# A change to a kernel

A Trainium2 kernel in raw Bass. Each change is traced through the code before it is run; then its result is given, and at the end why.

## The inputs

From the reference program:

~~~python
D_MODEL = 1024
BATCH = 1
SEQ = 256
DEPTH = 2
D_MIX = D_MODEL
GROUP_W = D_MIX // 4
ROPE_THETA = 500000.0
NORM_EPS = 1e-6
Q_BLOCK = 128
NEG = -1e30
FORCE = 1e4
F32 = jnp.float32
MLA_HEADS = 4
MLA_NOPE = 64
MLA_ROPE = 32
MLA_V = GROUP_W // MLA_HEADS
MLA_Q_RANK = 192
MLA_KV_RANK = 128
NSA_HEADS = 4
NSA_HD = GROUP_W // NSA_HEADS
NSA_ROT = NSA_HD // 4
CMP_STRIDE = 16
CMP_LEN = 2 * CMP_STRIDE
SEL_LEN = 64
SEL_TOPN = 16
WINDOW = 512
LRU_W = GROUP_W
LRU_BLOCKS = 4
LRU_BW = LRU_W // LRU_BLOCKS
LRU_C = 8.0
CONV_W = 4
SSD_HEADS = 4
SSD_HD = GROUP_W // SSD_HEADS
SSD_GROUPS = 2
SSD_STATE = 128
SSD_CHUNK = 128
SSD_DI = SSD_HEADS * SSD_HD
SSD_XBC = SSD_DI + 2 * SSD_GROUPS * SSD_STATE
MLA_COLS = MLA_Q_RANK + MLA_KV_RANK + MLA_ROPE
NSA_COLS = NSA_HEADS * NSA_HD + 6 * NSA_HD + 3 * NSA_HEADS
LRU_COLS = 2 * LRU_W
SSD_COLS = SSD_DI + SSD_XBC + SSD_HEADS
IN_COLS = MLA_COLS + NSA_COLS + LRU_COLS + SSD_COLS
D_FF = 3584
N_EXPERTS = 8
TOP_K = 2
~~~

The reference program's inputs, by name, type and shape:

~~~text
x: float32 [1, 256, 1024]
positions: int32 [256]
norm_mix: float32 [2, 1024]
w_in: float32 [2, 1024, 2544]
mla_q_norm: float32 [2, 192]
mla_w_uq: float32 [2, 192, 384]
mla_kv_norm: float32 [2, 128]
mla_w_ukv: float32 [2, 128, 512]
nsa_cmp_pe: float32 [2, 2, 32, 64]
nsa_w_cmp: float32 [2, 2, 2048, 64]
lru_conv_w: float32 [2, 4, 256]
lru_conv_b: float32 [2, 256]
lru_w_gate: float32 [2, 2, 4, 64, 64]
lru_b_gate: float32 [2, 2, 256]
lru_lambda: float32 [2, 256]
ssd_conv_w: float32 [2, 4, 768]
ssd_conv_b: float32 [2, 768]
ssd_dt_bias: float32 [2, 4]
ssd_a_log: float32 [2, 4]
ssd_d: float32 [2, 4]
group_norm: float32 [2, 4, 256]
w_out: float32 [2, 1024, 1024]
norm_ffn: float32 [2, 1024]
ffn_w_gate: float32 [1, 1024, 3584]
ffn_w_up: float32 [1, 1024, 3584]
ffn_w_down: float32 [1, 3584, 1024]
moe_router: float32 [1, 1024, 8]
moe_w_gate: float32 [1, 8, 1024, 3584]
moe_w_up: float32 [1, 8, 1024, 3584]
moe_w_down: float32 [1, 8, 3584, 1024]
norm_final: float32 [1024]
~~~

## The kernel

This version passes the check below. Parts that the changes do not touch are left out, as marked.

~~~python
from contextlib import ExitStack
import numpy as np
import concourse.bass as bass
from concourse import mybir
F32 = mybir.dt.float32
F32R = mybir.dt.float32r
I32 = mybir.dt.int32
U32 = mybir.dt.uint32
ALU = mybir.AluOpType
ACT = mybir.ActivationFunctionType
AX = mybir.AxisListType
P = 128
# ... lines 13 to 16 left out
QK = NOPE + ROPE
HD, NROT, NH = 64, 16, 4
CSTRIDE, CLEN = 16, 32
SSD_H, SSD_G = 4, 2
GW = 256
RING = 7
SLOT = 2048
FC = 512
SPLIT = 3
RW = 64
W_OUT_ORDER = (2, 3, 0, 1)
def trunk(nc, x, positions, norm_mix, w_in, mla_q_norm, mla_w_uq, mla_kv_norm, mla_w_ukv, nsa_cmp_pe,
# ... lines 29 to 31 left out
    D = x.shape[2]
    S = x.shape[1]
    L = norm_mix.shape[0]
    TB = S // P
    KT = D // P
    FF = ffn_w_gate.shape[2]
    NCH = FF // FC
    FT = FC // P
    NE = moe_w_gate.shape[1]
    NC = S // CSTRIDE - 1
    O_NSA = QR + KVR + ROPE
    O_LRU = O_NSA + NH * HD + 6 * HD + 3 * NH
# ... lines 44 to 49 left out
    UA = 512
    UB = O_LRU - UA
    UT = O_LRU + SSD_H
    MIX_SLOTS, FFN_SLOTS = 14, 6 * NCH
    assert MIX_SLOTS % RING == 0 and FFN_SLOTS % RING == 0
    BASE_MIX = [0, MIX_SLOTS + FFN_SLOTS]
    BASE_FFN = [MIX_SLOTS, 2 * MIX_SLOTS + FFN_SLOTS]
# ... lines 57 to 59 left out
    with ctx:
        def sb(name, shape, dt=F32):
            return ctx.enter_context(nc.sbuf_tensor(name, shape, dt))
        def sem(name):
            return ctx.enter_context(nc.semaphore(name))
        ring = sb("ring", [P, RING, SLOT])
        ident = sb("ident", [P, P])
        upper = sb("upper", [P, P])
        strict = sb("strict", [P, P])
        ones = sb("ones", [P, P])
# ... lines 70 to 74 left out
        prow = sb("prow", [P, L, P])
        par = sb("par", [P, L, P])
# ... lines 77 to 79 left out
        pe_row = sb("pe_row", [CLEN, L, P])
# ... lines 81 to 97 left out
        xres = sb("xres", [P, TB, D])
        hn = sb("hn", [P, TB, D])
        hT = sb("hT", [P, KT, S])
        stat = sb("stat", [P, 44])
        rstd = sb("rstd", [P, 44])
        flag = sb("flag", [P, 1])
# ... lines 104 to 117 left out
        lraw = take(4, 3 + S)
        yd = work[:, 0:TB * GW].rearrange("p (t c) -> p t c", t=TB)
        xraw = take(6, 3 + S)
# ... lines 121 to 129 left out
        sgate = take(2, FC)
        hid = take(2, FC)
# ... lines 132 to 139 left out
        hT_hi = parts("hT_hi", KT, S)
        hT_lo = parts("hT_lo", KT, S)
# ... lines 142 to 144 left out
        utok = take(TB, UT)
# ... lines 146 to 175 left out
        zs = take(TB, GW)
# ... lines 177 to 183 left out
        coef = take(8, 4)
# ... lines 185 to 190 stand in the diff
        xT_hi = parts("xT_hi", KT, P)
# ... lines 192 to 228 left out
        banks = [ctx.enter_context(nc.psum_tensor(f"bank{i}", [P, 512], F32)) for i in range(8)]
        slot_full = [sem(f"slot_full{i}") for i in range(RING)]
        x_in, prow_in, mixw_in, misc_in = sem("x_in"), sem("prow_in"), sem("mixw_in"), sem("misc_in")
        late_in = sem("late_in")
        pos_in, prow_zero, lru_w_zero = sem("pos_in"), sem("prow_zero"), sem("lru_w_zero")
        consts_ready, inv_ready = sem("consts_ready"), sem("inv_ready")
        pool_chain, dve_chain, act_chain = sem("pool_chain"), sem("dve_chain"), sem("act_chain")
        for_dve, dve_took = sem("for_dve"), sem("dve_took")
        for_act, act_took = sem("for_act"), sem("act_took")
        lam_args, lam_logs, half_b_ready = sem("lam_args"), sem("lam_logs"), sem("half_b_ready")
        rope_args, trig_ready = sem("rope_args"), sem("trig_ready")
        ms_ready, rstd_ready = sem("ms_ready"), sem("rstd_ready")
        hn_ready, proj_done, res_ready = sem("hn_ready"), sem("proj_done"), sem("res_ready")
# ... lines 242 to 246 left out
        lru_conv, ssd_conv = sem("lru_conv"), sem("ssd_conv")
# ... lines 248 to 254 stand in the diff
        sel_ready, ranks_done, steer_ready = sem("sel_ready"), sem("ranks_done"), sem("steer_ready")
# ... lines 256 to 264 left out
        half_added, raw_turned = sem("half_added"), sem("raw_turned")
# ... lines 266 to 269 left out
        PR, n = {}, 0
        for name, rows in (("mix", 8), ("ffn", 8), ("grp", 8), ("lcw", 8), ("lcb", 2), ("lbg", 4), ("lam", 2),
                           ("scw", 24), ("scb", 6), ("kvn", 1), ("qn", 2)):
# ... lines 273 to 305 left out
        filled_by = [[], []]
        mark = {}
        block = ctx.enter_context(nc.Block())
        @block.tensor
        def _(pe):
            gave = [0, 0]
            def bank(who):
                k = gave[who]
                gave[who] += 1
                if k >= 4:
                    pe.wait_ge((dve_took, act_took)[who], k - 3)
                return banks[4 * who + k % 4]
            given = [0, 0]
            def give(mm, who):
                given[who] += 1
# ... lines 321 to 346 stand in the diff
                pe.matmul(o, x_hi, w, start=start, stop=False)
                return pe.matmul(o, x_lo, w, start=False, stop=False)
            def parts_of(u0, base, at, low):
# ... lines 350 to 353 left out
# ... lines 354 to 361 stand in the diff
                        w = parts_of(u0, base, at, low).rearrange("p (k n) -> p k n", k=4)
# ... lines 363 to 368 stand in the diff
                    mm.then_inc(units_used, 1)
                def down(c, h):
# ... lines 371 to 388 stand in the diff
                    for i in range(n):
                        v = (c * n + i) % 2
                        pe.wait_ge(hid_ready, s0 + (c * n + i + 1))
# ... lines 392 to 417 left out
# ... lines 418 to 437 stand in the diff
                                    give(mm, 1)
                        mm.then_inc(units_used, 1)
# ... lines 440 to 476 left out
                def up_project():
                    pe.wait_ge(cT_ready, l + 1)
                    pe.wait_ge(mixw_in, 64 * (l + 1))
                    for tb in range(TB):
# ... lines 481 to 486 left out
                        give(pe.matmul(b[:, :], ckvT[:, tb * P:(tb + 1) * P], w_ukv[:, :], start=True, stop=True), 1)
                    mark["qkv", l] = gave[1]
# ... lines 489 to 494 stand in the diff
# ... lines 495 to 497 left out
                for hp in range(2):
                    b = bank(1)
                    for i in range(2):
                        c0 = O_NSA + (2 * hp + i) * HD
# ... lines 502 to 685 left out
                def project_output(i):
                    if i == 0:
# ... lines 688 to 704 stand in the diff
# ... lines 705 to 707 left out
# ... lines 708 to 722 stand in the diff
                                          ident[:, :])
# ... lines 724 to 741 left out
            pe.matmul(banks[3][:, 0:NE], ones[:, :], sel[:, 1, :], start=False, stop=True)\
# ... lines 743 to 749 stand in the diff
# ... lines 750 to 821 left out
        def _(sp):
# ... lines 823 to 850 left out
            def expert_loads(e, j, lo, hi):
                for at in range(lo, hi):
                    first_down = AT["down", 0]
                    if at != first_down:
                        sp.wait_ge(lo_ready, j * FFN_SLOTS
                                   + (BASE_FFN[1] + at - RING + (2 if at == first_down - 1 else 1)))
# ... lines 857 to 879 stand in the diff
                ffn_load(ffn_w_gate[0], ffn_w_up[0], ffn_w_down[0], at, BASE_FFN[0] + at)
            mixer_loads(1)
            for at in range(RING):
                wait_free(BASE_FFN[1] + at)
# ... lines 884 to 899 left out
        def _(pool):
            chain = [0]
            def link(ins):
                chain[0] += 1
                ins.then_inc(pool_chain, 1)
                pool.wait_ge(pool_chain, chain[0])
            pool.dma_start(pos_i[:, :], positions.rearrange("(t p) -> p t", p=P),
                           allow_slow_non_contiguous=True).then_inc(pos_in, 16)
            def mixer_weights(l):
                pool.dma_start(w_uq[:, :, :], mla_w_uq[l].rearrange("(i p) n -> p i n", p=96)).then_inc(mixw_in, 16)
                pool.dma_start(w_ukv[:, :], mla_w_ukv[l]).then_inc(mixw_in, 16)
# ... lines 911 to 927 stand in the diff
                                    pattern=[[1, P]], channel_multiplier=-1))
            link(pool.affine_select(out=cbias[:, P:2 * P], in_=cbias[:, P:2 * P], compare_op=ALU.is_ge, fill=NEG,
                                    base=0, pattern=[[-1, P]], channel_multiplier=1))
            for tb in range(TB):
                for m, fill in ((cmask, 0.0), (cmbias, NEG)):
                    link(pool.affine_select(out=m[:, tb, :], in_=m[:, tb, :], compare_op=ALU.is_ge, fill=fill,
                                            base=tb * P - (CLEN - 1), pattern=[[-CSTRIDE, NC]],
# ... lines 935 to 947 left out
            for l in range(L):
# ... lines 949 to 968 left out
                if l == 0:
                    pool.wait_ge(*filled_by[0][mark["cmp", 0] - 1])
                    mixer_weights(1)
# ... lines 972 to 978 stand in the diff
# ... lines 979 to 999 left out
        def _(act):
            chain = [0]
            took = [0]
            def link(ins):
                chain[0] += 1
                ins.then_inc(act_chain, 1)
                act.wait_ge(act_chain, chain[0])
            def filled():
                b = banks[4 + took[0] % 4]
                act.wait_ge(*filled_by[1][took[0]])
                took[0] += 1
                return b
            squares = [0]
            def mean_square(dst_set, i, src, n, to):
                if squares[0]:
                    act.wait_ge(ms_ready, squares[0])
# ... lines 1016 to 1021 stand in the diff
                fills[p % RING] += 16 * dmas
                act.wait_ge(slot_full[p % RING], fills[p % RING])
                if p >= SPLIT:
# ... lines 1025 to 1035 stand in the diff
                    i = (base + at) % RING
                    landed[i] += 16
                    if at < ahead:
                        return
                    act.wait_ge(slot_full[i], fill0 + (filled0[i] + landed[i]))
                    act.wait_ge(units_used, u0 + (at - SPLIT + 1))
                    act.activation(w_hi[:, (base + at) % SPLIT, :], ring[:, i, :], ACT.Copy).then_inc(hi_ready, 1)
# ... lines 1043 to 1047 left out
                for c in range(NCH):
# ... lines 1049 to 1053 left out
                    if c >= 1:
# ... lines 1055 to 1063 stand in the diff
                split(at_down(NCH - 1, 0))
                turned(NCH - 1)
                split(at_down(NCH - 1, 1))
            for l in range(L):
# ... lines 1068 to 1089 stand in the diff
                    act.activation(trig[:, :, :, :], rr[:, :, :, :], ACT.Sin).then_inc(trig_ready, 1)
                    act.wait_ge(lam_args, 1)
# ... lines 1092 to 1103 stand in the diff
                    mean_square(5 * l + 1, tb, utok[:, tb, 0:QR], QR, junk[:, 0, 0:QR])
                    mean_square(5 * l + 1, 2 + tb, utok[:, tb, QR:QR + KVR], KVR, junk[:, 1, 0:KVR])
# ... lines 1106 to 1203 left out
                for i, q in enumerate(W_OUT_ORDER):
# ... lines 1205 to 1208 left out
                    else:
                        act.wait_ge(dve_took, mark["yT", l, 2 if q == 3 else q])
                    act.activation(yT_hi[:, 2 * q:2 * q + 2, :], yT[:, 2 * q:2 * q + 2, :], ACT.Copy)\
                        .then_inc(yT_hi_ready, 1)
# ... lines 1213 to 1218 stand in the diff
                    if l == 1 and tb == 0:
# ... lines 1220 to 1224 left out
                if l == 1:
                    split(p + 15)
# ... lines 1227 to 1234 stand in the diff
            act.wait_ge(route_diff, 1)
            act.activation(topw[:, 1, :], topw[:, 0, :], ACT.Exp).then_inc(route_exp, 1)
            PER_JOB = 16 * FFN_SLOTS // RING
            def weighted_output(u0, jobs_before):
                act.wait_ge(units_used, u0)
# ... lines 1240 to 1279 left out
        def _(dve):
            chain = [0]
            took = [0]
            def link(ins):
                chain[0] += 1
                ins.then_inc(dve_chain, 1)
# ... lines 1286 to 1292 stand in the diff
                b = banks[took[0] % 4]
                dve.wait_ge(*filled_by[0][took[0]])
                took[0] += 1
                return b
            def take_bank(ins):
                ins.then_inc(dve_took, 1)
                dve.wait_ge(dve_took, took[0])
            dve.memset(prow[:, :, :], 0.0).then_inc(prow_zero, 1)
            dve.memset(lru_w[:, :, :, :, :], 0.0).then_inc(lru_w_zero, 1)
            def rope_start():
                dve.wait_ge(inv_ready, ROPE // 2)
                dve.wait_ge(pos_in, 16)
                link(dve.tensor_copy(pos_f[:, :], pos_i[:, :]))
                for tb in range(TB):
                    link(dve.tensor_scalar(ang[:, tb, :], inv[:, :], pos_f[:, tb:tb + 1], None, ALU.mult))
                TURN = 2 * np.pi
                MAGIC = 1.5 * 2.0 ** 23
                PARTS = [6.28125, 1.93500518798828125e-3]
                PARTS.append(TURN - sum(PARTS))
                for i in range(2):
                    link(dve.tensor_scalar(rk[:, i, :, :], ang[:, :, :], 1 / TURN, 0.25 * i, ALU.mult, ALU.add))
                    link(dve.tensor_scalar(rk[:, i, :, :], rk[:, i, :, :], MAGIC, None, ALU.add))
                    link(dve.tensor_scalar(rk[:, i, :, :], rk[:, i, :, :], -MAGIC, None, ALU.add))
                    src = ang
                    for part in PARTS:
                        s_ = src[:, :, :] if src is ang else rr[:, i, :, :]
                        link(dve.scalar_tensor_tensor(out=rr[:, i, :, :], in0=rk[:, i, :, :], scalar=-part, in1=s_,
                                                      op0=ALU.mult, op1=ALU.add))
                        src = rr
                link(dve.tensor_scalar(rr[:, 1, :, :], rr[:, 1, :, :], np.pi / 2, None, ALU.add))
                signal(dve.tensor_scalar(rr[:, :, :, :], rr[:, :, :, :], -3.1415925, 3.1415925, ALU.max, ALU.min),
                       "rope", rope_args)
# ... lines 1325 to 1327 left out
            def lam_start():
                lam = par[:, :, PR["lam"]:PR["lam"] + 2]
                link(dve.tensor_scalar(lru_t[:, :, 5, :], lam, -1.0, None, ALU.mult))
# ... lines 1331 to 1355 stand in the diff
                r = [rt[:, i, 0:n].rearrange(f"p ({names}) -> p {names}", **dict(zip("bc", shape[2:])))
# ... lines 1357 to 1361 left out
            def split(p, n=512):
                dve.wait_ge(hi_ready, p + 1)
                hi = w_hi[:, p % SPLIT, :].bitcast(F32).rearrange("p (k n) -> p k n", k=4)
# ... lines 1365 to 1382 stand in the diff
                        return
                    dve.wait_ge(hi_ready, u0 + (at + 1))
                    v = (base + at) % SPLIT
                    dve.tensor_tensor(w_lo[:, v, :], ring[:, (base + at) % RING, :], w_hi[:, v, :].bitcast(F32),
                                      ALU.subtract).then_inc(lo_ready, 1)
                def turned(c):
                    for i in range(n):
                        v = (c * n + i) % 2
                        dve.wait_ge(hidT_hi_ready, s0 + (c * n + i + 1))
                        dve.tensor_tensor(hidT_lo[:, v, :], banks[2 + v][:, :], hidT_hi[:, v, :].bitcast(F32),
                                          ALU.subtract).then_inc(hidT_lo_ready, 1)
# ... lines 1394 to 1403 stand in the diff
# ... lines 1404 to 1420 left out
            for l in range(L):
# ... lines 1422 to 1444 stand in the diff
                    link(dve.tensor_scalar(w_, e_, 1.0, None, ALU.add))
# ... lines 1446 to 1469 left out
                for tb in range(TB):
# ... lines 1471 to 1476 left out
# ... lines 1477 to 1485 stand in the diff
# ... lines 1486 to 1490 left out
                gain = par[0:96, l, PR["qn"]:PR["qn"] + 2].unsqueeze(2).broadcast_to([96, 2, S])
# ... lines 1492 to 1494 left out
                take_bank(dve.tensor_scalar(ckvT[:, :], b[:, 0:S], pcol(l, "kvn"), None, ALU.mult))
# ... lines 1496 to 1500 left out
                def conv(dst, raw, w, bias_, n, lo, hi):
# ... lines 1502 to 1510 left out
# ... lines 1511 to 1516 stand in the diff
# ... lines 1517 to 1519 left out
                kpe = utok[:, :, QR + KVR:QR + KVR + ROPE].unsqueeze(2).broadcast_to([P, TB, MLA_H, ROPE])
# ... lines 1521 to 1530 stand in the diff
                    pos = pe_t[:, l, 16 * i:16 * i + 16].unsqueeze(2).broadcast_to([P, 16, NC])
# ... lines 1532 to 1745 left out
                if l == 1:
# ... lines 1747 to 1752 left out
# ... lines 1753 to 1772 stand in the diff
# ... lines 1773 to 1776 left out
                dve.tensor_tensor(row_to[:, :], slotv[:, 0:1], spare_part[:, :], ALU.subtract).then_inc(to_ready, 1)
# ... lines 1778 to 1787 left out
                signal(dve.tensor_scalar(hn[:, tb, :], xres[:, tb, :], r, None, ALU.mult), "hn", hn_ready)
# ... lines 1789 to 1963 left out
~~~

## The check

Each version is built for the chip and then run in the instruction-level simulator with its race detector on. The run must end, and the outputs must be finite and agree with the reference within bounds. A version can fail by a data race, a semaphore race, a deadlock, NaN or inf, wrong values, a read of memory that it has not written, or a refusal by the build. The simulator fills memory that was never written with NaN and refuses most reads of bytes that still belong to an earlier tile. The race detector takes semaphore waits and drains, with what follows from them, as order. Queue order serves between TensorE's matmuls and transposes, except in the row-tile case below; on another engine it does not order a compute instruction's write after an earlier compute instruction's read, whatever the distance. It also counts as data races, when nothing orders them, two engines on one PSUM bank and 32-partition quadrant, reads included; two matmuls from different row tiles of one tiling mode into one bank and quadrant; and two Pool instructions in which different Q7 cores both read or both write the same 16 partitions, the cores being counted from each operand's start partition. A wait on an engine's compute instruction covers its earlier compute instructions. Most reads of SBUF or PSUM bytes last written under another tensor's name are refused, padding included.

## Change 1, to the kernel above

~~~diff
--- before.py
+++ after.py
@@ -185,6 +185,8 @@
         lth = hn[:, 0, :].rearrange("p (i t) -> p i t", i=4)
         lt1, lt2 = (hn[:, 1, i * 2 * S:(i + 1) * 2 * S].rearrange("p (i t) -> p i t", i=2) for i in range(2))
         lrstd = lt2[:, 0, :]
+        rdiag = hn[:, 0, 0:TB * P].rearrange("p (t q) -> p t q", t=TB)
+        rrow = lt2[:, 0, :]
         la, ld, lb, lgate = (hT[:, 2 * i:2 * i + 2, :] for i in range(4))
         yT = hT
         used[0] = in_scratch
@@ -248,7 +250,7 @@
         lru_vec, lru_act, ssd_vec, ssd_act = sem("lru_vec"), sem("lru_act"), sem("ssd_vec"), sem("ssd_act")
         dec_ready = sem("dec_ready")
         hi_ready, lo_ready, units_used = sem("hi_ready"), sem("lo_ready"), sem("units_used")
-        hT_hi_ready, hT_lo_ready = sem("hT_hi_ready"), sem("hT_lo_ready")
+        hT_hi_ready, ident_ready, rdiag_ready = sem("hT_hi_ready"), sem("ident_ready"), sem("rdiag_ready")
         silu_done, hid_ready, hidT_done = sem("silu_done"), sem("hid_ready"), sem("hidT_done")
         hidT_hi_ready, hidT_lo_ready = sem("hidT_hi_ready"), sem("hidT_lo_ready")
         route_logits, route_diff, route_exp = sem("route_logits"), sem("route_diff"), sem("route_exp")
@@ -321,26 +323,40 @@
                 s = (for_dve, for_act)[who]
                 filled_by[who].append((s, given[who]))
                 mm.then_inc(s, 1)
-            def turn_normed(norm):
+            def turn_half(norm, b, tb, g):
+                for k in range(2):
+                    mm = pe.transpose(b[:, (2 * k + tb) * P:(2 * k + tb + 1) * P],
+                                      xres[:, tb, (2 * g + k) * P:(2 * g + k + 1) * P], ident[:, :])
+                if tb == TB - 1:
+                    give(mm, 0)
+            def turn_sums(norm):
+                mark["raw", norm] = gave[0]
                 b = [bank(0) for _ in range(4)]
                 for tb in range(TB):
-                    pe.wait_ge(hn_ready, TB * norm + tb + 1)
-                    for g in range(4):
-                        for k in range(2):
-                            mm = pe.transpose(b[g][:, (2 * k + tb) * P:(2 * k + tb + 1) * P],
-                                              hn[:, tb, (2 * g + k) * P:(2 * g + k + 1) * P], ident[:, :])
-                        if tb == TB - 1:
-                            give(mm, 0)
-                            mark["turned", norm, g] = gave[0] - 3 + g
+                    for h in range(2):
+                        pe.wait_ge(half_added, 4 * (norm - 1) + 2 * tb + h + 1)
+                        for g in (2 * h, 2 * h + 1):
+                            turn_half(norm, b[g], tb, g)
+            pe.wait_ge(ident_ready, 1)
+            pe.wait_ge(x_in, 16 * TB)
+            b_par = bank(0)
+            mark["raw", 0] = gave[0]
+            b_x = [bank(0) for _ in range(3)]
+            for g in range(3):
+                turn_half(0, b_x[g], 0, g)
             pe.wait_ge(consts_ready, 1)
             pe.wait_ge(prow_in, 16 * N_PROW)
-            b = bank(0)
             for l in range(L):
-                pe.transpose(b[:, l * P:(l + 1) * P], prow[:, l, :], ident[:, :])
+                pe.transpose(b_par[:, l * P:(l + 1) * P], prow[:, l, :], ident[:, :])
             for l in range(L):
-                mm = pe.transpose(b[:, 2 * P + l * CLEN:2 * P + (l + 1) * CLEN], pe_row[:, l, :],
+                mm = pe.transpose(b_par[:, 2 * P + l * CLEN:2 * P + (l + 1) * CLEN], pe_row[:, l, :],
                                   ident[0:CLEN, 0:CLEN])
             give(mm, 0)
+            for g in range(3):
+                turn_half(0, b_x[g], 1, g)
+            b_x = bank(0)
+            for tb in range(TB):
+                turn_half(0, b_x, tb, 3)
             def products3(o, x_hi, x_lo, w, start, stop, low):
                 if low:
                     return pe.matmul(o, x_hi, w, start=False, stop=stop)
@@ -354,8 +370,6 @@
                 return (w_lo if low else w_hi)[:, (base + at) % SPLIT, :]
             def ffn(n, base, x_hi, x_lo, u0, s0, more=None, first=False):
                 def project(bank0, c, h, at):
-                    if n == TB and bank0 == 0 and c == 0:
-                        pe.wait_ge(hT_lo_ready, 4 + 2 * h + 2)
                     if first and bank0 == 0 and c == 0:
                         pe.wait_ge(x0_lo, h + 1)
                     for low in (False, True):
@@ -363,6 +377,8 @@
                         for i in range(n):
                             for k in range(4):
                                 t = slice(i * P, (i + 1) * P)
+                                if n == TB and bank0 == 0 and c == 0 and i == 0 and k % 2 == 0 and not low:
+                                    pe.wait_ge(dve_took, mark["raw", 1] + 2 * h + k // 2 + 1)
                                 mm = products3(banks[bank0 + (c * n + i) % 2][:, :], x_hi[:, 4 * h + k, t],
                                                x_lo[:, 4 * h + k, t], w[:, k, :], h == 0 and k == 0,
                                                h == 1 and k == 3, low)
@@ -371,18 +387,18 @@
                     if h == 0:
                         pe.wait_ge(hidT_lo_ready, s0 + n * (c + 1))
                     last = c == NCH - 1 and h == 1
-                    order = [(i, low) for i in range(n) for low in (False, True)] if last else \
-                        [(i, low) for low in (False, True) for i in range(n)]
-                    for i, low in order:
+                    order = [(i, low, (half,)) for i in range(n) for half in range(2) for low in (False, True)] if last \
+                        else [(i, low, (0, 1)) for low in (False, True) for i in range(n)]
+                    for i, low, halves in order:
                         w = parts_of(u0, base, at_down(c, h), low).rearrange("p (f n) -> p f n", f=2)
                         v = (c * n + i) % 2
-                        for half in range(2):
+                        for half in halves:
                             for f in range(2):
                                 t = slice((2 * h + f) * P, (2 * h + f + 1) * P)
                                 mm = products3(banks[4 + 2 * i + half][:, :], hidT_hi[:, v, t],
                                                hidT_lo[:, v, t], w[:, f, half * 512:(half + 1) * 512],
                                                c == 0 and h == 0 and f == 0, last and f == 1, low)
-                        if last and low and i < n - 1:
+                        if n == TB and last and low and (i, halves) != (n - 1, (1,)):
                             mm.then_inc(proj_done, 1)
                     mm.then_inc(units_used, 1)
                 def turn_hid(c):
@@ -418,20 +434,21 @@
                 down(NCH - 1, 0)
                 down(NCH - 1, 1)
             for l in range(L):
-                turn_normed(2 * l)
+                if l > 0:
+                    turn_sums(2 * l)
                 p = BASE_MIX[l]
                 (qtok, kcat, vtok, xb, xbc, qT, kT, nqT, kvcT, ksT, kwT, kcT, vc, nacs, cin, xtok, xdt, dec1,
                  dec0) = mix_bufs[l]
                 def by_token(p, n, first):
                     b = [bank(1), bank(1)]
                     for h in range(2):
-                        if first:
-                            pe.wait_ge(hT_lo_ready, 8 * l + 2 * h + 2)
                         for low in (False, True):
                             w = parts_of(p, p, h, low).rearrange("p (k n) -> p k n", k=4)
                             for tb in range(TB):
                                 t = slice(tb * P, (tb + 1) * P)
                                 for k in range(4):
+                                    if first and tb == 0 and k % 2 == 0 and not low:
+                                        pe.wait_ge(dve_took, mark["raw", 2 * l] + 2 * h + k // 2 + 1)
                                     mm = products3(b[tb][:, 0:n], hT_hi[:, 4 * h + k, t], hT_lo[:, 4 * h + k, t],
                                                    w[:, k, 0:n], h == 0 and k == 0, h == 1 and k == 3, low)
                                 if h == 1 and low and tb == 0:
@@ -489,6 +506,11 @@
                 by_token(p, UA, True)
                 by_token(p + 2, UB + SSD_H, False)
                 mark["u", l] = gave[1]
+                pe.wait_ge(rdiag_ready, l + 1)
+                b = bank(0)
+                for tb in range(TB):
+                    mm = pe.matmul(b[:, tb * P:(tb + 1) * P], ones[:, :], rdiag[:, tb, :], start=True, stop=True)
+                give(mm, 0)
                 by_channel(p + 4, 0)
                 by_channel(p + 6, 1, between=turn_latents)
                 mark["D", l] = gave[1]
@@ -688,17 +710,17 @@
                         pe.wait_ge(act_took, gave[1])
                     pe.wait_ge(yT_lo_ready, 4 * l + i + 1)
                     last = i == 3
-                    order = [(tb, low) for tb in range(TB) for low in (False, True)] if last else \
-                        [(tb, low) for low in (False, True) for tb in range(TB)]
-                    for tb, low in order:
+                    order = [(tb, low, (half,)) for tb in range(TB) for half in range(2) for low in (False, True)] \
+                        if last else [(tb, low, (0, 1)) for low in (False, True) for tb in range(TB)]
+                    for tb, low, halves in order:
                         w = parts_of(p, p, i, low).rearrange("p (k n) -> p k n", k=2)
-                        for half in range(2):
+                        for half in halves:
                             for k in range(2):
                                 kk, t = 2 * W_OUT_ORDER[i] + k, slice(tb * P, (tb + 1) * P)
                                 mm = products3(banks[4 + 2 * tb + half][:, :], yT_hi[:, kk, t], yT_lo[:, kk, t],
                                                w[:, k, half * 512:(half + 1) * 512], i == 0 and k == 0,
                                                last and k == 1, low)
-                        if last and low and tb == 0:
+                        if last and low and (tb, halves) != (TB - 1, (1,)):
                             mm.then_inc(proj_done, 1)
                     mm.then_inc(units_used, 1)
                 turn_output(2)
@@ -708,15 +730,14 @@
                 for i in range(1, 4):
                     project_output(i)
                 if l == 0:
-                    turn_normed(2 * l + 1)
+                    turn_sums(2 * l + 1)
                 pe.wait_ge(act_took, gave[1])
                 pe.wait_ge(dve_took, gave[0])
                 if l == 0:
                     ffn(TB, BASE_FFN[0], hT_hi, hT_lo, BASE_FFN[0], 0)
-                    pe.wait_ge(res_ready, 4)
             for tb in range(TB):
                 for h in range(2):
-                    pe.wait_ge(half_added, 2 * tb + h + 1)
+                    pe.wait_ge(half_added, 8 + 2 * tb + h + 1)
                     for i in range(4):
                         d = 4 * h + i
                         mm = pe.transpose(banks[2 * tb + h][:, i * P:(i + 1) * P], xres[:, tb, d * P:(d + 1) * P],
@@ -743,7 +764,7 @@
                 .then_inc(ranks_done, 1)
             fill_time(1)
             pe.wait_ge(pick0_ready, 1)
-            pe.wait_ge(hn_ready, TB * 2 * L)
+            pe.wait_ge(hn_ready, TB)
             for d in range(KT):
                 for tb in range(TB):
                     mm = pe.matmul(banks[6 + d // 4][:, (d % 4) * P:(d % 4 + 1) * P], hn[:, tb, d * P:(d + 1) * P],
@@ -857,23 +878,6 @@
                     ffn_load(moe_w_gate[0, e], moe_w_up[0, e], moe_w_down[0, e], at, BASE_FFN[1] + at)
             for tb in range(TB):
                 sp.dma_start(xres[:, tb, :], x[0, tb * P:(tb + 1) * P, :]).then_inc(x_in, 16)
-            def rows(name, src, n, cols=P):
-                r0 = PR[name]
-                sp.dma_start(prow[r0:r0 + n, :, 0:cols], src).then_inc(prow_in, 16)
-            sp.wait_ge(prow_zero, 1)
-            rows("mix", norm_mix.rearrange("l (a b) -> a l b", b=P), 8)
-            rows("ffn", norm_ffn.rearrange("l (a b) -> a l b", b=P), 8)
-            rows("grp", group_norm.rearrange("l g (a b) -> (g a) l b", b=P), 8)
-            rows("lcw", lru_conv_w.rearrange("l g (a b) -> (g a) l b", b=P), 8)
-            rows("lcb", lru_conv_b.rearrange("l (a b) -> a l b", b=P), 2)
-            rows("lbg", lru_b_gate.rearrange("l g (a b) -> (g a) l b", b=P), 4)
-            rows("lam", lru_lambda.rearrange("l (a b) -> a l b", b=P), 2)
-            rows("scw", ssd_conv_w.rearrange("l g (a b) -> (g a) l b", b=P), 24)
-            rows("scb", ssd_conv_b.rearrange("l (a b) -> a l b", b=P), 6)
-            rows("kvn", mla_kv_norm.rearrange("l (a b) -> a l b", b=P), 1)
-            rows("qn", mla_q_norm.rearrange("l (a b) -> a l b", b=96), 2, 96)
-            sp.dma_start(pe_row[:, :, :].rearrange("r l (i d) -> r (l i) d", i=2),
-                         nsa_cmp_pe.rearrange("l i r d -> r (l i) d")).then_inc(prow_in, 16)
             mixer_loads(0)
             for at in range(FFN_SLOTS):
                 wait_free(BASE_FFN[0] + at)
@@ -911,17 +915,17 @@
                 for i in range(2):
                     pool.dma_start(w_cmp[i * HD:(i + 1) * HD, :, :],
                                    nsa_w_cmp[l, i].rearrange("(j d) e -> d j e", d=HD)).then_inc(mixw_in, 16)
+            link(pool.memset(ident[:, :], 0.0))
+            pool.affine_select(out=ident[:, :], in_=ident[:, :], compare_op=ALU.not_equal, fill=1.0, base=0,
+                               pattern=[[-1, P]], channel_multiplier=1).then_inc(ident_ready, 1)
             inv_freq = np.float32(ROPE_THETA) ** (-np.arange(0, ROPE, 2, dtype=np.float32) / np.float32(ROPE))
             for i in range(16):
                 pool.memset(inv[:, i:i + 1], float(inv_freq[i])).then_inc(inv_ready, 1)
             link(pool.memset(ones[:, :], 1.0))
-            link(pool.memset(ident[:, :], 0.0))
             link(pool.memset(cbias[:, :], 0.0))
             link(pool.memset(cmask[:, :, :], 1.0))
             link(pool.memset(cmbias[:, :, :], 0.0))
             link(pool.memset(minus_half[:, :], -0.5))
-            link(pool.affine_select(out=ident[:, :], in_=ident[:, :], compare_op=ALU.not_equal, fill=1.0, base=0,
-                                    pattern=[[-1, P]], channel_multiplier=1))
             link(pool.affine_select(out=upper[:, :], in_=ones[:, :], compare_op=ALU.is_ge, fill=0.0, base=0,
                                     pattern=[[1, P]], channel_multiplier=-1))
             link(pool.affine_select(out=strict[:, :], in_=ones[:, :], compare_op=ALU.is_ge, fill=0.0, base=-1,
@@ -972,7 +976,7 @@
                 roots(1, 0, False)
                 roots(1, 1)
             for tb in range(TB):
-                pool.wait_ge(hn_ready, TB * (2 * L - 1) + tb + 1)
+                pool.wait_ge(hn_ready, tb + 1)
                 pool.dma_start(normed_rows[tb * P:(tb + 1) * P, :], hn[:, tb, :]).then_inc(hn_stored, 16)
             for r0, tb in ((0, 0), (P, 1), (S, 0)):
                 pool.dma_start(sum_rows[r0:r0 + P, :], xres[:, tb, :]).then_inc(sums_stored, 16)
@@ -1016,6 +1020,23 @@
                 squares[0] += 1
                 act.activation(to, src, ACT.Square, scale=float(n) ** -0.5,
                                accum_out=stat[:, 4 * dst_set + i:4 * dst_set + i + 1]).then_inc(ms_ready, 1)
+            def rows(name, src, n, cols=P):
+                r0 = PR[name]
+                act.dma_start(prow[r0:r0 + n, :, 0:cols], src).then_inc(prow_in, 16)
+            act.wait_ge(prow_zero, 1)
+            rows("mix", norm_mix.rearrange("l (a b) -> a l b", b=P), 8)
+            rows("ffn", norm_ffn.rearrange("l (a b) -> a l b", b=P), 8)
+            rows("grp", group_norm.rearrange("l g (a b) -> (g a) l b", b=P), 8)
+            rows("lcw", lru_conv_w.rearrange("l g (a b) -> (g a) l b", b=P), 8)
+            rows("lcb", lru_conv_b.rearrange("l (a b) -> a l b", b=P), 2)
+            rows("lbg", lru_b_gate.rearrange("l g (a b) -> (g a) l b", b=P), 4)
+            rows("lam", lru_lambda.rearrange("l (a b) -> a l b", b=P), 2)
+            rows("scw", ssd_conv_w.rearrange("l g (a b) -> (g a) l b", b=P), 24)
+            rows("scb", ssd_conv_b.rearrange("l (a b) -> a l b", b=P), 6)
+            rows("kvn", mla_kv_norm.rearrange("l (a b) -> a l b", b=P), 1)
+            rows("qn", mla_q_norm.rearrange("l (a b) -> a l b", b=96), 2, 96)
+            act.dma_start(pe_row[:, :, :].rearrange("r l (i d) -> r (l i) d", i=2),
+                         nsa_cmp_pe.rearrange("l i r d -> r (l i) d")).then_inc(prow_in, 16)
             act.wait_ge(x_in, 16 * TB)
             fills = [0] * RING
             def split(p, dmas=1, n=512):
@@ -1025,11 +1046,16 @@
                     act.wait_ge(units_used, p - SPLIT + 1)
                 dst = w_hi[:, p % SPLIT, :].rearrange("p (k n) -> p k n", k=4)
                 act.activation(dst[:, :, 0:n], slot_k(p)[:, :, 0:n], ACT.Copy).then_inc(hi_ready, 1)
-            def split_input(norm):
+            def split_turned(norm):
+                l, which = divmod(norm, 2)
+                c0 = PR["ffn" if which else "mix"]
                 for g in range(4):
-                    act.wait_ge(dve_took, mark["turned", norm, g])
-                    act.activation(hT_hi[:, 2 * g:2 * g + 2, :], hT[:, 2 * g:2 * g + 2, :], ACT.Copy)\
-                        .then_inc(hT_hi_ready, 1)
+                    n = mark["raw", norm] + g
+                    act.wait_ge(*filled_by[0][n])
+                    for k in range(2):
+                        hi = act.activation(hT_hi[:, 2 * g + k, :], banks[n % 4][:, k * S:(k + 1) * S], ACT.Copy,
+                                            scale=par[:, l, c0 + 2 * g + k:c0 + 2 * g + k + 1])
+                    hi.then_inc(hT_hi_ready, 1)
             def ffn(n, base, u0, s0, fill0, filled0, ahead, more=None):
                 landed = [0] * RING
                 def split(at):
@@ -1055,9 +1081,15 @@
                         turned(c - 1)
                     split(at_up(c, 1))
                     act.wait_ge(units_used, u0 + (at_gate(c, 1) + 1))
+                    if c == 0 and n == TB:
+                        act.wait_ge(rstd_ready, 7)
                     for i in range(n):
                         v = (c * n + i) % 2
-                        act.activation(sgate[:, v, :], banks[v][:, :], ACT.Silu).then_inc(silu_done, 1)
+                        if n == TB:
+                            act.activation(sgate[:, v, :], banks[v][:, :], ACT.Silu, scale=rstd[:, 16 + i:17 + i])\
+                                .then_inc(silu_done, 1)
+                        else:
+                            act.activation(sgate[:, v, :], banks[v][:, :], ACT.Silu).then_inc(silu_done, 1)
                     if c >= 1:
                         split(at_down(c - 1, 0))
                         split(at_down(c - 1, 1))
@@ -1068,22 +1100,20 @@
                 p = BASE_MIX[l]
                 (qtok, kcat, vtok, xb, xbc, qT, kT, nqT, kvcT, ksT, kwT, kcT, vc, nacs, cin, xtok, xdt, dec1,
                  dec0) = mix_bufs[l]
-                if l > 0:
-                    split(p)
-                for tb in range(TB):
-                    if l > 0:
-                        act.wait_ge(res_ready, 2 + tb + 1)
-                    mean_square(5 * l, tb, xres[:, tb, :], D, hn[:, tb, :])
                 if l == 0:
                     for tb in range(TB):
-                        act.wait_ge(rstd_ready, tb + 1)
-                        act.activation(hn[:, tb, :], xres[:, tb, :], ACT.Copy, scale=rstd[:, tb:tb + 1])\
-                            .then_inc(hn_ready, 1)
+                        mean_square(0, tb, xres[:, tb, :], D, hn[:, tb, :])
                     split(p)
-                    split_input(0)
-                split(p + 1)
-                if l > 0:
-                    split_input(2 * l)
+                    act.wait_ge(dve_took, 1)
+                    split_turned(0)
+                    split(p + 1)
+                else:
+                    split(p)
+                    split(p + 1)
+                    split_turned(2 * l)
+                    for tb in range(TB):
+                        act.wait_ge(res_ready, 2 + tb + 1)
+                        mean_square(5 * l, tb, xres[:, tb, :], D, hn[:, tb, :])
                 split(p + 2, 2, UB + SSD_H)
                 if l == 0:
                     act.wait_ge(rope_args, 1)
@@ -1092,12 +1122,14 @@
                     act.activation(lru_t[:, :, 1, :], lru_t[:, :, 0, :], ACT.Exp).then_inc(lam_logs, 1)
                     act.wait_ge(lam_logs, 1)
                     act.activation(lru_t[:, :, 3, :], lru_t[:, :, 1, :], ACT.Ln, bias=1.0).then_inc(lam_logs, 1)
+                act.wait_ge(rstd_ready, 7 * l + 2)
                 for unit, n in ((0, UA), (1, UB + SSD_H)):
                     split(p + 3 + 2 * unit, 1 if unit else 2, 512 if unit else UB + SSD_H)
                     split(p + 4 + 2 * unit)
                     for tb in range(TB):
                         b = filled()
-                        act.activation(utok[:, tb, unit * UA:unit * UA + n], b[:, 0:n], ACT.Copy)\
+                        act.activation(utok[:, tb, unit * UA:unit * UA + n], b[:, 0:n], ACT.Copy,
+                                       scale=rstd[:, 20 * l + tb:20 * l + tb + 1])\
                             .then_inc(act_took, 1)
                 act.wait_ge(act_took, took[0])
                 for tb in range(TB):
@@ -1213,6 +1245,9 @@
                 split(p + 13)
                 filled0 = list(fills)
                 split(p + 14)
+                if l == 0:
+                    split(p + 15)
+                    split_turned(1)
                 for tb in range(TB):
                     act.wait_ge(res_ready, 4 * l + tb + 1)
                     mean_square(5 * l + 4, tb, xres[:, tb, :], D, hn[:, tb, :])
@@ -1227,8 +1262,6 @@
                     split(p + 16)
                     fills[:] = filled0
                 if l == 0:
-                    split(p + 15)
-                    split_input(1)
                     split(p + 16)
                     ffn(TB, BASE_FFN[0], BASE_FFN[0], 0, 0, filled0, 3)
                     fills[:] = [n + 16 * FFN_SLOTS // RING for n in filled0]
@@ -1286,7 +1319,7 @@
                 dve.wait_ge(dve_chain, chain[0])
             counts = {}
             def signal(ins, name, s):
-                counts[name] = counts.get(name, TB if name == "hn" else 0) + 1
+                counts[name] = counts.get(name, 0) + 1
                 ins.then_inc(s, 1)
                 dve.wait_ge(s, counts[name])
             def filled():
@@ -1331,25 +1364,18 @@
                 signal(dve.tensor_tensor(lru_t[:, :, 0, :], lru_t[:, :, 5, :], lam, ALU.min), "lam", lam_args)
                 signal(dve.tensor_scalar(half_b[:, :, :], par[:, :, PR["lbg"]:PR["lbg"] + 4], 0.5, None, ALU.mult),
                        "half_b", half_b_ready)
-            def normed(l2, turn_set):
-                for tb in range(TB if l2 else 0):
-                    dve.wait_ge(rstd_ready, 7 * (l2 // 2) + 5 * (l2 % 2) + tb + 1)
-                    signal(dve.tensor_scalar(hn[:, tb, :], xres[:, tb, :],
-                                             rstd[:, 4 * turn_set + tb:4 * turn_set + tb + 1], None, ALU.mult),
-                           "hn", hn_ready)
-                l, which = divmod(l2, 2)
+            def split_turned(norm):
+                l, which = divmod(norm, 2)
                 c0 = PR["ffn" if which else "mix"]
-                for g in range(6):
-                    if g < 4:
-                        b = filled()
-                        gain = par[:, l, c0 + 2 * g:c0 + 2 * g + 2].unsqueeze(2).broadcast_to([P, 2, S])
-                        take_bank(dve.tensor_tensor(hT[:, 2 * g:2 * g + 2, :],
-                                                    b[:, :].rearrange("p (k t) -> p k t", k=2), gain, ALU.mult))
-                    if g >= 2 and l2 < 3:
-                        dve.wait_ge(hT_hi_ready, 4 * l2 + g - 1)
-                        at = slice(2 * (g - 2), 2 * (g - 1))
-                        dve.tensor_tensor(hT_lo[:, at, :], hT[:, at, :], hT_hi[:, at, :].bitcast(F32), ALU.subtract)\
-                            .then_inc(hT_lo_ready, 1)
+                for g in range(4):
+                    b = filled()
+                    dve.wait_ge(hT_hi_ready, 4 * norm + g + 1)
+                    for k in range(2):
+                        at = 2 * g + k
+                        lo = dve.scalar_tensor_tensor(out=hT_lo[:, at, :], in0=b[:, k * S:(k + 1) * S],
+                                                      scalar=par[:, l, c0 + at:c0 + at + 1],
+                                                      in1=hT_hi[:, at, :].bitcast(F32), op0=ALU.mult, op1=ALU.subtract)
+                    take_bank(lo)
             def rope(v, cos, sin, shape):
                 n = int(np.prod(shape[1:]))
                 names = " ".join("abc"[:len(shape) - 1])
@@ -1365,18 +1391,16 @@
                 dst = w_lo[:, p % SPLIT, :].rearrange("p (k n) -> p k n", k=4)
                 dve.tensor_tensor(dst[:, :, 0:n], slot_k(p)[:, :, 0:n], hi[:, :, 0:n], ALU.subtract)\
                     .then_inc(lo_ready, 1)
-            def add_sums(tb, by_half=False):
-                for half in range(2):
-                    r = xres[:, tb, half * 512:(half + 1) * 512]
-                    ins = dve.tensor_tensor(r, r, banks[4 + 2 * tb + half][:, :], ALU.add)
-                    if by_half:
-                        signal(ins, "half", half_added)
-                    if half == 1:
-                        if by_half:
-                            ins = dve.tensor_copy(flag[:, 0:1], ones[:, 0:1])
-                        signal(ins, "res", res_ready)
-                    elif not by_half:
-                        link(ins)
+            def add_sums(stage, unit):
+                for tb in range(TB):
+                    for half in range(2):
+                        if (tb, half) == (TB - 1, 1):
+                            dve.wait_ge(units_used, unit + 1)
+                        else:
+                            dve.wait_ge(proj_done, 3 * stage + 2 * tb + half + 1)
+                        r = xres[:, tb, half * 512:(half + 1) * 512]
+                        signal(dve.tensor_tensor(r, r, banks[4 + 2 * tb + half][:, :], ALU.add), "half", half_added)
+                    signal(dve.tensor_copy(flag[:, 0:1], ones[:, 0:1]), "res", res_ready)
             def ffn(n, base, u0, s0, ahead, more=None):
                 def split(at):
                     if at < ahead:
@@ -1394,10 +1418,17 @@
                 def hidden(c):
                     dve.wait_ge(units_used, u0 + (at_up(c, 1) + 1))
                     dve.wait_ge(silu_done, s0 + n * (c + 1))
+                    if c == 0 and n == TB:
+                        dve.wait_ge(rstd_ready, 7)
                     for i in range(n):
                         v = (c * n + i) % 2
-                        dve.tensor_tensor(hid[:, v, :], sgate[:, v, :], banks[2 + v][:, :], ALU.mult)\
-                            .then_inc(hid_ready, 1)
+                        if n == TB:
+                            dve.scalar_tensor_tensor(out=hid[:, v, :], in0=banks[2 + v][:, :],
+                                                     scalar=rstd[:, 16 + i:17 + i], in1=sgate[:, v, :],
+                                                     op0=ALU.mult, op1=ALU.mult).then_inc(hid_ready, 1)
+                        else:
+                            dve.tensor_tensor(hid[:, v, :], sgate[:, v, :], banks[2 + v][:, :], ALU.mult)\
+                                .then_inc(hid_ready, 1)
                 for c in range(NCH):
                     split(at_gate(c, 0))
                     split(at_gate(c, 1))
@@ -1422,23 +1453,30 @@
                 p = BASE_MIX[l]
                 (qtok, kcat, vtok, xb, xbc, qT, kT, nqT, kvcT, ksT, kwT, kcT, vc, nacs, cin, xtok, xdt, dec1,
                  dec0) = mix_bufs[l]
+                split_turned(2 * l)
+                if l == 0:
+                    split(p)
+                split(p + 1)
                 link(dve.memset(lraw[:, 0:2, 0:3], 0.0))
                 link(dve.memset(xraw[:, :, 0:3], 0.0))
+                if l == 0:
+                    lam_start()
+                    rope_start()
+                split(p + 2, UB + SSD_H)
+                dve.wait_ge(rstd_ready, 7 * l + 2)
+                for tb in range(TB):
+                    ins = dve.tensor_scalar(rdiag[:, tb, :], ident[:, :], rstd[:, 20 * l + tb:20 * l + tb + 1], None,
+                                            ALU.mult)
+                    if tb == 0:
+                        link(ins)
+                    else:
+                        signal(ins, "rdiag", rdiag_ready)
                 if l > 0:
-                    split(p)
                     dve.wait_ge(late_in, 16 * 2)
                     link(dve.memset(router[:, KT * NE:RW + (KT - 1) * NE], 0.0))
                     gain = par[:, 1, PR["ffn"]:PR["ffn"] + KT].unsqueeze(2).broadcast_to([P, KT, NE])
                     folded = router[:, 0:KT * NE].rearrange("p (k e) -> p k e", k=KT)
                     signal(dve.tensor_tensor(folded, folded, gain, ALU.mult), "router", router_ready)
-                normed(2 * l, 5 * l)
-                if l == 0:
-                    split(p)
-                split(p + 1)
-                if l == 0:
-                    lam_start()
-                    rope_start()
-                split(p + 2, UB + SSD_H)
                 if l == 0:
                     dve.wait_ge(lam_logs, 2)
                     e_, w_, lg, d_, t_ = (lru_t[:, :, i, :] for i in (1, 2, 3, 4, 5))
@@ -1477,9 +1515,11 @@
                     else:
                         signal(ins, "cn", cn_ready)
                 split(p + 8)
+                b = filled()
+                take_bank(dve.tensor_copy(rrow[:, :], b[:, 0:S]))
                 for i in range(4):
                     b = filled()
-                    take_bank(dve.tensor_copy(lraw[:, i, 3:3 + S], b[:, 0:S]))
+                    take_bank(dve.tensor_tensor(lraw[:, i, 3:3 + S], b[:, 0:S], rrow[:, :], ALU.mult))
                 cosn, sinn = trig[:, 1, :, 0:16:2], trig[:, 0, :, 0:16:2]
                 def rope_nsa(c0, n, step):
                     v = utok[:, :, c0:c0 + n * step].rearrange("p t (h d) -> p t h d", h=n)
@@ -1511,6 +1551,8 @@
                     return ins
                 dve.wait_ge(act_took, mark["D", l])
                 signal(conv(xb, lraw, "lcw", "lcb", 2, 0, 2), "lru_conv", lru_conv)
+                link(dve.tensor_tensor(xraw[:, 0:4, 3:3 + S], xraw[:, 0:4, 3:3 + S],
+                                       rrow.unsqueeze(1).broadcast_to([P, 4, S]), ALU.mult))
                 link(conv(xbc, xraw, "scw", "scb", 6, 0, 3))
                 dve.wait_ge(act_took, mark["qkv", l])
                 sh = [P, TB, MLA_H, ROPE // 2]
@@ -1521,10 +1563,11 @@
                 signal(dve.tensor_copy(kcat[:, :, :, NOPE:QK], kpe), "qk_roped", qk_roped)
                 for i in range(2):
                     b = filled()
-                    take_bank(dve.tensor_copy(xraw[:, 4 + i, 3:3 + S], b[:, 0:S]))
+                    take_bank(dve.tensor_tensor(xraw[:, 4 + i, 3:3 + S], b[:, 0:S], rrow[:, :], ALU.mult))
                 for tb in range(TB):
                     b = filled()
-                    take_bank(dve.tensor_copy(zs[:, tb, :], b[:, 0:GW]))
+                    take_bank(dve.tensor_scalar(zs[:, tb, :], b[:, 0:GW], rstd[:, 20 * l + tb:20 * l + tb + 1], None,
+                                                ALU.mult))
                 dve.wait_ge(act_took, mark["nsa", l])
                 for i in range(2):
                     src = kvcT[:, 16 * i:16 * i + 16 * NC].rearrange("p (n j) -> p j n", j=16)
@@ -1753,20 +1796,14 @@
                     link(dve.memset(tokv[:, :, 2:3], 1.0))
                     link(dve.tensor_copy(slot_w[:, :], slotv[:, 1:2]))
                     dve.tensor_copy(row_to[:, :], spare_row[:, :]).then_inc(to_ready, 1)
-                dve.wait_ge(proj_done, 2 * l + 1)
-                add_sums(0, l == 1)
-                dve.wait_ge(units_used, p + 14)
-                add_sums(1, l == 1)
+                add_sums(2 * l, p + 13)
                 if l == 0:
-                    normed(2 * l + 1, 5 * l + 4)
-                if l == 0:
+                    split_turned(1)
                     split(p + 15)
                     split(p + 16)
                     ffn(TB, BASE_FFN[0], BASE_FFN[0], 0, 3)
-                    dve.wait_ge(proj_done, 2)
-                    add_sums(0)
-                    dve.wait_ge(units_used, BASE_FFN[0] + FFN_SLOTS)
-                    add_sums(1)
+                    split(BASE_MIX[1])
+                    add_sums(1, BASE_FFN[0] + FFN_SLOTS - 1)
             def rows_to(jobs_before):
                 dve.wait_ge(y_added, jobs_before * 16)
                 dve.wait_ge(slotv_took, jobs_before)
~~~

### Trace

1. The hunks in order.
- Views: `rdiag` is hn[:,0,0:256] and `rrow` is lt2[:,0,:], that is hn[:,1,512:768].
- Semaphores: `hT_lo_ready` goes; `ident_ready` and `rdiag_ready` come.
- PE start: raw xres is transposed (`turn_half`, `turn_sums`); `b_par` and `b_x` are taken with `bank(0)`.
- PE ffn, `by_token`, `project_output`: waits move to `dve_took`; the last unit runs bank by bank with three `proj_done` per stage.
- PE mixer: a new `bank(0)` and matmul `ones` x `rdiag`, before `by_channel(p + 4, 0)`.
- PE tail: `half_added` offset 8, `hn_ready` TB.
- SP to ACT: the prow loads move. Pool: ident is built first.
- ACT: `split_turned` reads PSUM with the gain; rstd moves to utok, Silu and the mean-square order.
- DVE: `split_turned`, `add_sums(stage, unit)`, `rdiag`, a new `rrow` fill, and rstd on lraw, xraw, zs, hid.

2. Start of PE. `bank(0)` calls: b_par k=0, three b_x k=1..3, `mark["raw", 0]` = 1, then the fourth group k=4. The last waits `dve_took` >= k-3 = 1, the parameter bank. Gives go par, g0, g1, g2, g3, matching DVE fills 0..4. ACT reads `banks[n % 4]` with n = 1..4, so banks 1, 2, 3, 0. These agree with the PE banks. `act.wait_ge(dve_took, 1)` covers par before its use as a scale.

3. Do ACT and DVE collide on one bank in `split_turned`? ACT waits `filled_by[0][n]`; DVE waits `hT_hi_ready, 4 * norm + g + 1`, incremented on ACT's second read. ACT's reads therefore end before DVE's begin, and the bank is released by DVE's `take_bank(lo)`. One PSUM operand per DVE instruction is legal. PE's wait `mark["raw", 2 * l] + 2 * h + k // 2 + 1` is 2 for h=0, k=0 and 5 for h=1, k=2: groups 0 and 3. This closes.

4. `half_added` and `proj_done`. Stages 0, 1, 2 give half counts 1..4, 5..8, 9..12. `turn_sums(1)` waits 1..4, `turn_sums(2)` waits 5..8, the tail 9..12. `proj_done` gives three per stage; DVE waits 3*stage+1, +2, +3 for the first three banks and `units_used` for the fourth. The removed `res_ready, 4` wait protected banks 4..7; `turn_sums(2)` reaches half 8 before `by_token` writes them. Counts agree.

5. Banks 0..3 after the FFN: `bank(0)` counts only `dve_took`, while Silu and `hidT_hi` read those banks on ACT. DVE waits `silu_done` and `hidT_hi_ready` before its `add_sums`, and PE waits `half_added` 5 before the first transpose. That orders it.

6. The new bank in the mixer, layer 0. `rdiag` takes k=5, bank 1, waiting `dve_took` >= 2. It becomes DVE fill 5, the `rrow` fill.
Next is `by_channel(p + 4, 0)`. DVE takes its result as four separate fills (`for i in range(4): b = filled()` into lraw), so four `bank(0)` calls, k=6, 7, 8, 9. Their waits are `dve_took` >= 3, 4, 5, 6. The first three are met by par and the four groups (count 5). The value 6 needs fill 5, `rrow`, to be taken. Bank 1 of k=9 is indeed the bank that holds rdiag's product.

7. When does DVE take `rrow`? The printed order is:
`split(p + 8)`, then `b = filled()`, then `take_bank(dve.tensor_copy(rrow[:, :], b[:, 0:S]))`.
So DVE passes `split(p + 8)` first. It opens with `dve.wait_ge(hi_ready, p + 1)`, here base+9 increments.
Those come from ACT's `split`, one per unit, in order. ACT's split of unit 8 waits `act.wait_ge(units_used, p - SPLIT + 1)`; with SPLIT = 3 and layer 0's base 0 that is `units_used` >= 6: units 0..5 all consumed by PE.

8. Does unit 5 finish without bank k=9? Units 4 and 5 are what `by_channel(p + 4, 0)` reads: a slot is 2048 = 4 k-tiles x 512 columns, and D has 8 k-tiles, so the two units are the two halves of the contraction for all 512 columns. The body of `by_channel` is left out, but each of the four 128-column channels needs the k-tiles of unit 5. Whatever its loop order, unit 5 cannot be finished before the fourth channel's bank is obtained. The following `by_channel(p + 6, 1)` confirms that p+4 and p+5 belong to this call.

9. Could a different earlier take raise `dve_took` to 6? DVE fills are taken in order: 0 par, 1..4 groups in `split_turned(0)`, 5 `rrow`. The latents (`turn_latents`) are turned during p+6, after `by_channel(p + 4, 0)`, and cannot be fill 5. No other `bank(0)` give is printed between the groups and rdiag, and the shown DVE order puts `rrow` after `split(p + 8)`.
The cycle is: PE holds at `dve_took` >= 6; DVE holds in `split(p + 8)` at `hi_ready` >= 9; ACT holds at `units_used` >= 6; PE alone can increment that. If ACT stops earlier it makes no difference.

10. Was the count harmless before? Old fills were par 0, groups 1..4, lraw 5..8. The last lraw bank k=8 waited `dve_took` >= 5, reached in `normed` before `split(p + 8)`. The added fill pushes k from 8 to 9, past what DVE can free by then. So the old count had no bank to spare, and the finding is not an artefact of misreading the order.

11. Remaining places. `rdiag` overwrites hn after `rstd_ready` 2, which follows the mean squares; PE reads it after `rdiag_ready`. ident reaches DVE through PE's `ident_ready` wait and the fills. `rrow` lies in lt2, whose other uses are left out, so a clash there stays open. xraw[0:4] is scaled after `act_took` reaches `mark["D", l]`. utok, lraw, zs, hid and Silu all receive rstd once. `hn_ready` counts from 0 with only the tail's signals printed. The moved prow DMAs wait `prow_zero` on ACT. DVE's early `split(BASE_MIX[1])` needs ACT's split after its ffn, which does not depend on `add_sums(1)`. None of these closes a second cycle.

12. Weighing. The bank cycle in layer 0's mixer depends on no timing: three engines wait on each other on every schedule, before any output exists. The possible overlap of `rrow` with unseen LRU code would come later and is uncertain. The forecast is a deadlock, met at the fourth bank of `by_channel(p + 4, 0)`.

Verdict before the run: it deadlocks (chance of passing: 5 in 100).

### Result

The version deadlocked.

~~~text
DeadlockException: Deadlock detected!
simulate(): machine quiescent with 19 timeline(s) still parked — deadlock:
  core 0 I-201: parked on SemWait { wait: SyncWait { sync_type: semaphore, id: 121, ant_name: Some("dve_took"), wait_mode: sem_ge_imm, wait_value: Some(6), wait_reg: None }, receive_overhead_ns: 12 }
  core 0 I-6269: parked on SemWait { wait: SyncWait { sync_type: semaphore, id: 156, ant_name: Some("lo_ready"), wait_mode: sem_ge_imm, wait_value: Some(8), wait_reg: None }, receive_overhead_ns: 0 }
  core 0 I-7155: parked on SemWait { wait: SyncWait { sync_type: semaphore, id: 129, ant_name: Some("ms_ready"), wait_mode: sem_ge_imm, wait_value: Some(8), wait_reg: None }, receive_overhead_ns: 35 }
  core 0 I-7368: parked on SemWait { wait: SyncWait { sync_type: semaphore, id: 157, ant_name: Some("units_used"), wait_mode: sem_ge_imm, wait_value: Some(5), wait_reg: None }, receive_overhead_ns: 8 }
[cut]
~~~

## Trying a fix

Steps 6 to 9 found this: PE's `dve_took` 6 is the fourth `by_channel(p + 4, 0)` bank. `units_used` 5 matches ACT's split of unit 7, one earlier than step 7 assumed. The `rrow` product must precede unit 3, and its take DVE's later splits.

~~~diff
--- before.py
+++ after.py
@@ -505,11 +505,11 @@
                     mark["qkv", l] = gave[1]
                 by_token(p, UA, True)
+                pe.wait_ge(rdiag_ready, l + 1)
+                b = bank(0)
+                for tb in range(TB):
+                    mm = pe.matmul(b[:, tb * P:(tb + 1) * P], ones[:, :], rdiag[:, tb, :], start=True, stop=True)
+                give(mm, 0)
                 by_token(p + 2, UB + SSD_H, False)
                 mark["u", l] = gave[1]
-                pe.wait_ge(rdiag_ready, l + 1)
-                b = bank(0)
-                for tb in range(TB):
-                    mm = pe.matmul(b[:, tb * P:(tb + 1) * P], ones[:, :], rdiag[:, tb, :], start=True, stop=True)
-                give(mm, 0)
                 by_channel(p + 4, 0)
                 by_channel(p + 6, 1, between=turn_latents)
@@ -1472,4 +1472,6 @@
                     else:
                         signal(ins, "rdiag", rdiag_ready)
+                b = filled()
+                take_bank(dve.tensor_copy(rrow[:, :], b[:, 0:S]))
                 if l > 0:
                     dve.wait_ge(late_in, 16 * 2)
@@ -1516,6 +1518,4 @@
                         signal(ins, "cn", cn_ready)
                 split(p + 8)
-                b = filled()
-                take_bank(dve.tensor_copy(rrow[:, :], b[:, 0:S]))
                 for i in range(4):
                     b = filled()
~~~

DVE has split units p to p+2 before it waits for `rrow`, and PE needs only p and p+1 to reach that product. `dve_took` then reaches 6 before the channels start, so their four banks are free. Fill order stays the same. The new risk is that `rrow` lives longer in `hn`, where left-out code may write; faults hidden behind the deadlock are the larger doubt. Chance of passing: 66 in 100.

The patched version passed the check.

The run confirms that the deadlock is gone and no second fault shows; the patched version was not run on a chip. It cures the cycle. It gives up an overlap: `by_token(p + 2, ...)` now waits on PE for `rdiag_ready`. The try's "must precede unit 3" is too strong: that follows from taking `rrow` on DVE at the new place, and that its unit 3 split comes later is a guess at left-out lines. That `dve_took` reaches 6 "before the channels start" rests on the same guess, as PE has no wait for it there; the cure needs only that the take no longer depends on units that PE uses up in the channels.

## Why change 1 failed

The rule is the code's own `bank`: call k waits for k - 3 takes, and takes go in fill order, so one added fill raises the count that each later call waits for by one, and the fourth call after it waits for the take of the added fill itself. In the passing kernel the lraw banks were 5 to 8 and needed at most 5 takes, the parameter bank and four groups, all made before `split(p + 8)`. These are real semaphore waits, so a chip would hang likewise (not run).

The trace in hindsight. The forecast was right, by the true cause: steps 6 and 7 decided it. Step 9 is false in detail: "DVE holds in `split(p + 8)` at `hi_ready` >= 9; ACT holds at `units_used` >= 6". The message shows `units_used` >= 5, so ACT is likely at unit 7 and DVE, in left-out lines, likely at `hi_ready` >= 8. Step 9's "If ACT stops earlier it makes no difference" holds for the verdict, though not for a repair: moving the take just ahead of `split(p + 8)` would likely not be early enough.

Steps 6 and 8 inferred the body of `by_channel`; the printed 6 agrees with bank 9. Step 11's open doubt about `rrow` in lt2 is settled for the simulator: the patched version keeps that view and fills it earlier still.

To carry over. When a change adds a bank to a rotating pool, recount which take each later bank now waits for, and check that the taker can reach it without work that the engine waiting for the bank does only after that wait.
